# A change to a kernel

A Trainium2 kernel in Tile. Each change is traced through the code before it is run; then its result is given, and at the end why.

## The inputs

From the reference program:

~~~python
D_MODEL = 2048
BATCH = 1
SEQ = 256
DEPTH = 1
DEC_BATCH = 8
DEC_SEQ = 4
PAST_LEN = 2048
PAGE_SIZE = 128
LRU_WIDTH = D_MODEL // 2
LRU_BLOCKS = 8
LRU_BS = LRU_WIDTH // LRU_BLOCKS
LRU_C = 8.0
CONV_W = 4
GLA_HEADS = 4
GLA_DK = D_MODEL // 4 // GLA_HEADS
GLA_DV = D_MODEL // 2 // GLA_HEADS
GLA_RANK = 16
GLA_TAU = 16.0
GLA_CHUNK = 64
MLSTM_HEADS = 4
MLSTM_WIDTH = D_MODEL // 2
MLSTM_DH = MLSTM_WIDTH // MLSTM_HEADS
MLSTM_QKV_BS = 4
MLSTM_NB = MLSTM_WIDTH // MLSTM_QKV_BS
MLSTM_CHUNK = 64
D_FF = 4 * D_MODEL
N_BRANCH = 3
EPS = 1e-6
SPLIT_SIZES = (LRU_WIDTH, GLA_HEADS * GLA_DK, GLA_HEADS * GLA_DK, GLA_HEADS * GLA_DV, GLA_RANK,
               GLA_HEADS * GLA_DV, MLSTM_WIDTH, MLSTM_WIDTH, 2 * MLSTM_HEADS, N_BRANCH * D_MODEL)
D_IN = (LRU_WIDTH + 2 * GLA_HEADS * GLA_DK + 2 * GLA_HEADS * GLA_DV + GLA_RANK
        + 2 * MLSTM_WIDTH + 2 * MLSTM_HEADS + N_BRANCH * D_MODEL)
kernel_name = 'hybrid_rglru_gla_mlstm_decoder_step'
~~~

The reference program's inputs, by name, type and shape:

~~~text
x_prompt: float32 [1, 256, 2048]
x_sample: float32 [8, 4, 2048]
c_prompt: float32 [1, 2048]
c_sample: float32 [8, 2048]
state_lru_h: float32 [1, 8, 1024]
state_lru_conv: float32 [1, 8, 3, 1024]
state_gla: float32 [1, 8, 4, 128, 256]
state_mlstm_C: float32 [1, 8, 4, 256, 256]
state_mlstm_n: float32 [1, 8, 4, 256]
state_mlstm_m: float32 [1, 8, 4]
state_mlstm_conv: float32 [1, 8, 3, 1024]
w_ada: float32 [1, 2048, 12288]
b_ada: float32 [1, 12288]
g_norm1: float32 [1, 2048]
g_norm2: float32 [1, 2048]
w_in: float32 [1, 2048, 12312]
lru_conv_w: float32 [1, 4, 1024]
lru_conv_b: float32 [1, 1024]
lru_w_a: float32 [1, 8, 128, 128]
lru_b_a: float32 [1, 1024]
lru_w_x: float32 [1, 8, 128, 128]
lru_b_x: float32 [1, 1024]
lru_lam: float32 [1, 1024]
gla_w_g2: float32 [1, 16, 512]
gla_b_g: float32 [1, 512]
gla_g_norm: float32 [1, 256]
ml_conv_w: float32 [1, 4, 1024]
ml_conv_b: float32 [1, 1024]
ml_w_q: float32 [1, 256, 4, 4]
ml_w_k: float32 [1, 256, 4, 4]
ml_w_v: float32 [1, 256, 4, 4]
ml_b_if: float32 [1, 8]
ml_g_norm: float32 [1, 256]
w_br_lru: float32 [1, 1024, 2048]
w_br_gla: float32 [1, 1024, 2048]
w_br_ml: float32 [1, 1024, 2048]
w_out: float32 [1, 2048, 2048]
w_ff1: float32 [1, 2048, 8192]
w_ff2: float32 [1, 8192, 2048]
g_final: float32 [2048]
~~~

## The kernel

This version passes the check below. Parts that the changes do not touch are left out, as marked.

~~~python
import math
from contextlib import ExitStack, nullcontext
import concourse.bass as bass
import concourse.tile as tile
from concourse import mybir
from concourse._compat import with_exitstack
F32 = mybir.dt.float32
F32R = mybir.dt.float32r
AF = mybir.ActivationFunctionType
ALU = mybir.AluOpType
AX = mybir.AxisListType
P = 128
D = 2048
KT = D // P
NP = 256
NB = 8
TS = 4
NS = NB * TS
N = NP + NS
EPS = 1e-6
BIG = 3.4028235e38
SH1, SC1, GT1, SH2, SC2, GT2 = range(6)
NPRE = 3
F16 = mybir.dt.float16
BF16 = mybir.dt.bfloat16
I32 = mybir.dt.int32
# ... lines 27 to 33 left out
    off, at = {}, 0
# ... lines 35 to 42 left out
def trunk(ctx, tc, io):
    nc = tc.nc
    PSUM = bass.MemoryType.PSUM
    V, S, G, T, Q = nc.vector, nc.scalar, nc.gpsimd, nc.tensor, nc.sync
    cp = ctx.enter_context(tc.tile_pool(name="cp", bufs=1))
    big = ctx.enter_context(tc.tile_pool(name="big", bufs=1))
    wp = ctx.enter_context(tc.tile_pool(name="wp", bufs=3))
    sp = ctx.enter_context(tc.tile_pool(name="sp", bufs=2))
    pm = ctx.enter_context(tc.tile_pool(name="pm", bufs=4, space=PSUM))
    px = ctx.enter_context(tc.tile_pool(name="px", bufs=2, space=PSUM))
    pi = ctx.enter_context(tc.tile_pool(name="pi", bufs=1, space=PSUM))
    pa = ctx.enter_context(tc.tile_pool(name="pa", bufs=1, space=PSUM))
    ring = ctx.enter_context(tc.tile_pool(name="ring", bufs=1))
    ctx.enter_context(tc.manual_schedule(engines={mybir.EngineType.SP}))
    uid = [0]
    def nm(s):
        uid[0] += 1
        return f"{s}_{uid[0]}"
    def slot(i, dt=F32):
        return big.tile([P, 8, N], dt, tag=f"s{i}", name=nm(f"s{i}"))
    def flat(t):
        return t.rearrange("p a n -> p (a n)")
    def misc():
        return px.tile([P, 512], F32, tag="px", name=nm("px"))
    def longp():
        return pi.tile([P, 512], F32, tag="pi", name=nm("pi"))
    def sc(shape, tag, bufs=2):
        return sp.tile(shape, F32, tag=tag, name=nm(tag), bufs=bufs)
# ... lines 71 to 85 left out
    def row(n):
        return sp.tile([P, N], F32, tag=f"r_{n}", name=nm("row"), bufs=1)
    def t288(dt=F32):
        return sp.tile([P, N], dt, tag="t288", name=nm("t288"), bufs=5)
# ... lines 90 to 98 left out
    at = {"raw": (None,), "hi": (None,), "lo": (None,), "n": 0}
    bufs = {"raw": 3, "hi": 3, "lo": 3}
    def weight_tile(kind):
        i = at[kind][at["n"] % len(at[kind])]
        dt = F32 if kind == "raw" else F32R
        if i is None:
            return wp.tile([P, 1024], dt, tag=kind, name=nm(kind), bufs=bufs[kind])
        if i == "st":
            return sp.tile([P, 1028], dt, tag="st", name=nm("st"), bufs=2)[:, 0:1024]
        return flat(slot(i, dt))[:, 0:1024]
# ... lines 109 to 111 left out
    def stream(w, blk, act, kt, evac, g0=0, width=512, ahead=True, k0=0, kg=2, behind=None):
        nm_t = width // P
        pss = [pm.tile([P, 512], F32, tag="mm", name=nm("mm")) for _ in range(nm_t)]
        for g in range(k0 // kg, kt // kg):
            with tc.high_priority() if ahead else nullcontext():
                raw, hi, lo = (t.rearrange("p (k m) -> p k m", k=kg) for t in weight_tiles())
                Q.dma_start(raw, w[blk, g0 + g].rearrange("p (k m) -> p k m", k=kg))
                pace["hi"] = S.activation(hi, raw, AF.Copy)
                with tc.issue_after(behind.ins) if behind and g == 0 else nullcontext():
                    pace["lo"] = V.tensor_tensor(out=lo, in0=raw, in1=hi.bitcast(F32), op=ALU.subtract)
            def part(m, kk, i):
                k = kg * g + kk
                ps, ms = pss[m][:, :N], slice(m * P, (m + 1) * P)
                xh, xl = act(k)
                w, x = ((hi, xh), (hi, xl), (lo, xh))[i]
                pace["last"] = T.matmul(ps, w[:, kk, ms], x, start=k == k0 and i == 0, stop=k == kt - 1 and i == 2)
            if behind and g == 0:
                for i in range(3):
                    for kk in range(kg):
                        for m in range(nm_t):
                            with tc.issue_after(pace["last"].ins) if pace["last"] else nullcontext():
                                part(m, kk, i)
                yield
                continue
            if behind and g == 1:
                for m in range(nm_t):
                    for kk in range(kg):
                        for i in range(2):
                            with tc.issue_after(pace["last"].ins):
                                part(m, kk, i)
            for m in range(nm_t):
                for kk in range(kg):
                    for i in range(2 if behind and g == 1 else 0, 3):
                        part(m, kk, i)
                if g == kt // kg - 1:
                    with tc.high_priority():
                        evac(m, pss[m][:, :N])
            yield
    pace = {"every": (), "n": 0, "last": None}
    def every(p, skip=0):
        pace.update(every=p.split(), n=-skip)
    def run(gen):
        for _ in gen:
            if pace["every"]:
                if pace["n"] >= 0:
                    step(pace["every"][pace["n"] % len(pace["every"])])
                pace["n"] += 1
            for g in list(side):
                with tc.high_priority(), ExitStack() as behind:
                    for e in ("last", "lo", "hi", "prod"):
                        behind.enter_context(tc.issue_after(pace[e].ins))
                    if next(g, side) is side:
                        side.remove(g)
    side = []
    def beside(g):
        side.append(g)
        return g
    def finish(g):
        while g in side:
            if next(g, side) is side:
                side.remove(g)
    ct, th9 = (t288()[:, 0:KT * 9].rearrange("p (k c) -> p k c", k=KT) for _ in range(2))
    Q.dma_start(ct, io["ct"])
    S.activation(th9, ct, AF.Tanh, scale=0.5)
    V.scalar_tensor_tensor(th9, th9, 1.0, ct, ALU.add, ALU.mult)
    silc = cp.tile([P, KT * 9 + 23], F32, tag="silc", name="silc")
    V.memset(silc[:, KT * 9:], 0.0)
    V.tensor_scalar(silc[:, 0:KT * 9].rearrange("p (k c) -> p k c", k=KT), th9, 0.5, None, ALU.mult)
    def words(a, i, dt):
        return a.bitcast(dt).rearrange("p (a two) -> p a two", two=2)[:, :, i]
    silp = cp.tile([P, KT * 32], BF16, tag="silp", name="silp")
    def silu_parts():
        o = silp.rearrange("p (k c) -> p k c", c=32)
        cols = KT * 9
        r, q = (t288()[:, 0:cols] for _ in range(2))
        G.memset(silp, 0.0)
        c3 = lambda a: a.rearrange("p (k c) -> p k c", k=KT)
        V.tensor_copy(o[:, :, 0:9], c3(words(silc[:, 0:cols], 1, BF16)))
        V.tensor_tensor(out=r, in0=silc[:, 0:cols], in1=words(silc[:, 0:cols], 1, BF16), op=ALU.subtract)
# ... lines 191 to 197 stand in the diff
    def by_feature(ps, h, n):
        t = t288()[:, 0:n]
        V.transpose(t, ps[:, 256 * h:256 * h + n])
        return t.rearrange("p (m c) -> p m c", c=32)
    slots = {"ids": (None,), "n": 1, "queue": Q}
    halves_of = {}
    def raw_tile():
        i = slots["ids"][slots["n"] % len(slots["ids"])]
        slots["n"] += 1
        if i is None:
            return [ring.tile([P, 2048], F32, tag="ag", name=nm("ag"))]
        if i in ("xh", "xl"):
            if i not in halves_of:
                halves_of[i] = flat(big.tile([P, KT, N], F32, tag=i, name=nm(i)))[:, 0:4096].rearrange("p (i m) -> p i m", i=2), [0, 1]
            t, turn = halves_of[i]
            turn.reverse()
            return [t[:, turn[0]]]
        if i == "st":
            return [sp.tile([P, 1028], F32, tag="st", name=nm("st"), bufs=2)[:, 0:1024] for _ in range(2)]
        return [flat(slot(i))[:, 0:2048]]
    def cond_product(name, load, each, cols, stat, finish):
        acc_ = []
        def products(raw, q):
            if not acc_:
                acc_.append(pa.tile([P, 512], F32, tag="pa", name=nm("pa")))
            ps = acc_[0]
            for i in range(each):
                k = each * q + i
                n = each // len(raw)
                views = [raw[i // n][:, cols * (i % n):cols * (i % n) + cols]] if n else raw
                w = cols // len(views)
                for h, v in enumerate(views):
                    v = v.rearrange("p (m j f) -> p j m f", j=4, f=32)
                    for j in range(4):
                        pace["prod"] = T.matmul(ps[32 * j:32 * j + 32, h * w // 4:(h + 1) * w // 4], stat(k), v[:, j],
                                                start=k == 0 and h == 0, stop=k == KT - 1, skip_group_check=True)
        def end():
            hs = range(-(-cols // 1024))
            with tc.high_priority():
                pvs = [by_feature(acc_[0], h, min(256, cols // 4 - 256 * h)) for h in hs]
            for h in hs:
                with tc.high_priority():
                    finish(h, pvs[h])
        n = KT // each
        for q in range(n):
            def ld(q=q):
                raw = raw_tile()
# ... lines 245 to 250 stand in the diff
            e = [[sc([P, 1], "ue", 12) for _ in range(2)] for _ in u]
# ... lines 252 to 259 stand in the diff
                S.activation(c, silp[:, 32 * k:32 * k + 32], AF.Copy, scale=t)
                V.scalar_tensor_tensor(words(w, 0, F16), w, scale, h, ALU.mult, ALU.subtract)
                yield
        def products(u, q):
            if not acc_:
                acc_.append(pa.tile([P, 512], F32, tag="pa", name=nm("pa")))
            ps = acc_[0]
            for _ in u[1]:
                pass
            for i, (w, h, c) in enumerate(u[0]):
                a = 0 if each == 2 else 256 * i
                for n, v in enumerate((h, words(w, 0, F16))):
                    v = v.rearrange("p (m j f) -> p j m f", j=4, f=32)
                    for j in range(4):
                        pace["prod"] = T.matmul(ps[32 * j:32 * j + 32, a:a + 256], c, v[:, j], start=q == i == n == 0,
                                                stop=q == KT // each - 1 and n == 1, skip_group_check=True)
        def end():
            for h in range(3 - each):
                with tc.high_priority():
                    pv = by_feature(acc_[0], h, 256)
                    o = sc([P, 8, 9], "cor")
                    V.tensor_tensor(out=o, in0=pv[:, :, 9:18], in1=pv[:, :, 18:27], op=ALU.add)
                    V.tensor_tensor(out=pv[:, :, 0:9], in0=pv[:, :, 0:9], in1=o, op=ALU.add)
                    finish(h, pv)
        for q in range(KT // each):
            def ld(q=q):
# ... lines 286 to 292 stand in the diff
    def ada_finish(kind, n=8):
        def finish(h, pv):
            r = slice(n * h, n * h + n)
            o = mod[:, kind, r, :]
            V.tensor_tensor(out=o, in0=pv[:, :, 0:9], in1=bada[:, kind, r].unsqueeze(2).to_broadcast([P, n, 9]), op=ALU.add)
            if kind in (SC1, SC2):
                gg = Pm("g1" if kind == SC1 else "g2")
                V.scalar_tensor_tensor(o, o, 1.0, gg[:, r].unsqueeze(2).to_broadcast([P, n, 9]), ALU.add, ALU.mult)
        return finish
    wada = {k: io["wada"][i] for i, k in enumerate((SH1, GT1, SH2, SC2, GT2))}
    def silu_c(k):
        return silc[:, 9 * k:9 * k + 32]
    def ada(kind):
        def load(raw, k):
            if len(raw) == 2:
                for h in range(2):
                    slots["queue"].dma_start(raw[h], wada[kind][h, k])
            else:
                slots["queue"].dma_start(raw[0].rearrange("p (h m) -> p h m", h=2), wada[kind][:, k].rearrange("h p m -> p h m"))
        return cond_product(kind, load, 1, 2048, silu_c, ada_finish(kind))
    def ada_half(name, kind, h, parts=False):
        def load(raw, q):
            for i, r in enumerate(raw):
                n = 2 // len(raw)
                a = 2 * q + n * i
                slots["queue"].dma_start(r.rearrange("p (k m) -> p k m", k=n), wada[kind][h, a:a + n].rearrange("k p m -> p k m"))
        if parts:
            return cond_parts(name, load, 2, lambda _, pv: ada_finish(kind)(h, pv))
        return cond_product(name, load, 2, 1024, silu_c, lambda _, pv: ada_finish(kind)(h, pv))
    def ada_quarter(name, h):
        def load(raw, q):
            n = 2048 // len(raw)
            for i, r in enumerate(raw):
                Q.dma_start(r, io["wsc"][h, q, :, n * i:n * i + n])
        return cond_product(name, load, 4, 512, silu_c, lambda _, pv: ada_finish(SC1, 4)(h, pv))
    def shift_product(dst, nb):
        def load(raw, k):
            slots["queue"].dma_start(raw[0][:, 0:512 * nb].rearrange("p (b m) -> p b m", b=nb),
                        io["win"][B_Q:B_Q + nb, k // 2, :, 512 * (k % 2):512 * (k % 2) + 512].rearrange("b p m -> p b m"))
        def add(h, o):
            n = o.shape[1]
            while h and shifts[0] in side:
                yield
            for m in range(n):
                d = dst[h][:, m, 0:NP]
                V.tensor_scalar(d, d, o[:, m, 0:1], None, ALU.add)
                yield
            d = smp(dst[h])[:, 0:n]
            G.tensor_tensor(out=d, in0=d, in1=o[:, :, 1:9].unsqueeze(3).to_broadcast([P, n, NB, TS]), op=ALU.add)
        def end(h, pv):
            o = sc([P, 8, 9], "cor")[:, 0:pv.shape[1]]
            V.tensor_copy(o, pv[:, :, 0:9])
            shifts.append(beside(add(h, o)))
        return cond_product("cor", load, 1, 512 * nb, lambda k: modf[:, (SH1 * KT + k) * 9:(SH1 * KT + k) * 9 + 32], end)
    done = set()
    held = []
    shifts = []
    def units():
        for h in range(4):
            yield from ada_quarter(f"sc{h}", h)
        yield from ada_half("sh0", SH1, 0)
        yield from ada_half("sh1", SH1, 1)
        yield from shift_product((qk, vv), NPRE)
# ... lines 356 to 362 stand in the diff
    also = {}
    def load_one():
        u = next(left, None)
        if u:
            held.append((u[0], u[1](), u[2], u[3]))
    late = []
    def evaluate():
        while late:
            late.pop()()
    def visit(n=99):
        evaluate()
        for _ in range(min(n, len(held))):
            name, raw, products, end = held.pop(0)
            products(raw)
            if end:
                done.add(name)
                if name == "gt0":
                    late.append(end)
                else:
                    end()
    def step(cs):
        for c in cs:
            if c == "L":
                load_one()
            elif c == "E":
                evaluate()
            elif c == "C":
                with tc.issue_after(pace["hi"].ins), tc.issue_after(pace["lo"].ins):
                    next((0 for u in held if len(u[1]) == 2 and next(u[1][1], 1) is None), 0)
            elif c in "VF":
                with tc.high_priority(), tc.issue_after(pace["last"].ins):
                    visit(4 if c == "F" else 99)
            elif c in also:
                also[c]()
    def drain(n):
# ... lines 398 to 404 stand in the diff
            return
        sq = t288()
        pace["sq"] = S.activation(sq, x, AF.Square)
        if k < KT - 3:
            G.tensor_tensor(out=s, in0=s, in1=sq, op=ALU.add)
            sq = s
        elif k == KT - 3:
            pair.append(sq)
        elif k == KT - 2:
            V.tensor_tensor(out=sq, in0=sq, in1=pair.pop(), op=ALU.add)
        if k in (KT - 4, KT - 2, KT - 1):
            pace["sum"] = T.matmul(ps[:, :N], ones, sq, start=k == KT - 4, stop=k == KT - 1)
    pair = []
    def sumsq_last(ps, x, k, s):
        sq = s if k == 0 else t288()
        pace["sq"] = S.activation(sq, x, AF.Square)
        if 0 < k < KT - 4:
            G.tensor_tensor(out=s, in0=s, in1=sq, op=ALU.add)
        else:
            pair.append(sq)
        if k == KT - 1:
            with tc.issue_after(pace["last"].ins):
                for i, q in enumerate(pair):
                    T.matmul(ps[:, :N], ones, q, start=i == 0, stop=i == 4)
    def inv_sqrt(r, src, **ka):
        with tc.high_priority():
            t = t288()
            V.transpose(t, src)
            c = sc([P, N // 32], "rsc", 1)
            S.activation(c, t[:, 0:N:32], AF.Sqrt, **ka)
            V.reciprocal(c, c)
            V.transpose(r.rearrange("p (a b) -> p a b", b=32), c.unsqueeze(2).to_broadcast([P, N // 32, 32]))
        return r
    def rstd_of(ps):
        return inv_sqrt(row("lf"), ps[:, :N], bias=eps, scale=1.0 / D)
    def smp(a):
        return a[..., NP:N].rearrange("p k (b t) -> p k b t", b=NB)
    def split(dst_h, dst_l, src):
        n = src.shape[1]
        step = 2 if len(src.shape) == 3 else n
        for a in range(0, n, step):
            r = slice(a, min(a + step, n))
            S.activation(dst_h[:, r], src[:, r], AF.Copy)
            V.tensor_tensor(out=dst_l[:, r], in0=src[:, r], in1=dst_h[:, r].bitcast(F32), op=ALU.subtract)
    def halves(a, b):
        return lambda k: a[:, k, :] if k < 8 else b[:, k - 8, :]
    xa, xb = slot(0), slot(1)
    xin = halves(xa, xb)
    for i in range(2):
        S.dma_start(xa[:, 2 * i:2 * i + 2, :], io["x"][:, 2 * i:2 * i + 2, :])
    xh = big.tile([P, KT, N], F32R, tag="xh", name="xh1")
    xl = big.tile([P, KT, N], F32R, tag="xl", name="xl1")
    ps = longp()
    def act1(k):
        return xh[:, k, :], xl[:, k, :]
    win = io["win"]
    def to_slot(dst, base):
        def f(m, p):
            S.copy(dst[:, base + m, :], p)
        return f
    slots.update(ids=(2, 3, 4, 5, 6, 7, None, "st"), n=0)
    for u in range(4):
        load_one()
    for u in range(4):
        sq = t288()
        S.activation(sq, xin(u), AF.Square)
        with tc.issue_after(pace["prod"].ins) if u else nullcontext():
            pace["sum"] = T.matmul(ps[:, :N], ones, sq, start=u == 0, stop=False)
        with tc.issue_after(pace["sum"].ins):
            visit(1)
    qk, vv = slot(8), slot(9)
    def pair_of(k):
        t = (xa, xb)[k // 8]
        return t[:, k % 8:k % 8 + 2, :], slice(k, k + 2)
    def samples(x, r, kind, op, V=V):
        xs, h = x[:, :, NP:N], xh[:, r, NP:N]
        V.tensor_tensor(out=smp(x), in0=smp(x), in1=mod[:, kind, r, 1:9].unsqueeze(3).to_broadcast([P, 2, NB, TS]), op=op)
        V.tensor_copy(h, xs)
        return V.tensor_tensor(out=xl[:, r, NP:N], in0=xs, in1=h.bitcast(F32), op=ALU.subtract)
    def scale(k, order=None):
        def then(i):
            if order is not None:
# ... lines 487 to 496 left out
        for i in range(2):
            f = mod[:, SC1, k + i, 0:1]
            with now(A):
                then(S.activation(xh[:, k + i, 0:NP], x[:, i, 0:NP], AF.Copy, scale=f))
            with now(W):
                l = then(V.scalar_tensor_tensor(xl[:, k + i, 0:NP], x[:, i, 0:NP], f, xh[:, k + i, 0:NP].bitcast(F32), ALU.mult, ALU.subtract))
# ... lines 503 to 507 left out
        V.tensor_tensor(out=x[:, :, NP:N], in0=x[:, :, NP:N], in1=rs[:, NP:N].unsqueeze(1).to_broadcast([P, 2, NS]), op=ALU.mult)
    def shift(k):
        x, r = pair_of(k)
        samples(x, r, SH1, ALU.add)
        for i in range(2):
            f = mod[:, SH1, k + i, 0:1]
            S.activation(xh[:, k + i, 0:NP], x[:, i, 0:NP], AF.Identity, bias=f)
            V.scalar_tensor_tensor(xl[:, k + i, 0:NP], x[:, i, 0:NP], f, xh[:, k + i, 0:NP].bitcast(F32), ALU.add, ALU.subtract)
# ... lines 516 to 522 left out
        V.tensor_tensor(out=d, in0=d, in1=rs.unsqueeze(1).to_broadcast([P, 4, N]), op=ALU.mult)
# ... lines 524 to 572 left out
    also.update(X=more_x, N=norm_part)
# ... lines 574 to 577 left out
    every(". . LL L LV XNN L L LX LN FNLL XL LNNF LL L L FL L L LF LL LL LL FLL")
# ... lines 579 to 586 left out
    every("L FL L L . V" + " L L L L . V" * 3)
    slots.update(ids=(5, 3, 6, 7, None, 0), n=0, queue=G)
# ... lines 589 to 595 left out
    def conv(x, y, w, b, state, cout, scr, tiles=range(8)):
        w = w.rearrange("p (k j) -> p k j", k=8)
        f = flat(scr)
# ... lines 599 to 620 left out
    def lru():
# ... lines 622 to 628 left out
        S.activation(e, e, AF.Exp, scale=-1.0)
        V.tensor_scalar(s, e, 2.0, None, ALU.add)
        V.reciprocal(s, s)
        V.tensor_tensor(out=s, in0=s, in1=e, op=ALU.mult)
        V.tensor_tensor(out=z, in0=s, in1=s, op=ALU.mult)
# ... lines 634 to 639 left out
        V.tensor_tensor(out=a_, in0=a_, in1=s, op=ALU.mult)
# ... lines 641 to 652 left out
        wa = flat(wax)[:, 0:1024].rearrange("p (n d) -> p n d", n=8)
        wx = flat(wax)[:, 1024:2048].rearrange("p (n d) -> p n d", n=8)
        G.dma_start(flat(wax)[:, 0:2048], io["lruw"])
        yield from conv(lx, uc, Pm("lcw"), Pm("lcb"), "lst", "o_lconv", slot(1), range(4, 8))
# ... lines 657 to 680 left out
        st = sc([P, 8, NB], "lh0", 1)
        V.tensor_tensor(out=st, in0=aa[:, :, NP:N:TS], in1=Pm("h0").rearrange("p (k b) -> p k b", k=8), op=ALU.mult)
        V.tensor_tensor(out=thi[:, :, NP:N:TS], in0=thi[:, :, NP:N:TS], in1=st, op=ALU.add)
# ... lines 684 to 686 left out
        for h in range(8):
            r = slice(h * N, (h + 1) * N)
            V.tensor_tensor_scan(flat(hh)[:, r], flat(aa)[:, r], flat(thi)[:, r], 0.0, ALU.mult, ALU.add)
# ... lines 690 to 695 left out
        ylru.extend([slot(0, F32R), slot(1, F32R)])
# ... lines 697 to 706 left out
    for b in range(2):
        run(stream(win, B_LRU + b, act1, KT, to_slot(lx, 4 * b)))
        if b == 0:
            lru_ = beside(lru())
            wn = sp.tile([P, 1028], F32, tag="st", name=nm("st"), bufs=2)[:, 0:512].rearrange("p (k c) -> p k c", k=KT)
            Q.dma_start(wn, io["wsm"].rearrange("p (k c) -> p k c", k=KT))
    whole_x.append(lx)
    drain("cor")
    visit()
    every("")
    sm = cp.tile([P, N], F32, tag="sm", name="sm")
    with tc.high_priority(), tc.issue_after(pace["prod"].ins):
        p = misc()
        for i in range(4):
            for n, t in enumerate((xh, xl)):
# ... lines 722 to 724 left out
        S.copy(sm, p[:, :N])
# ... lines 726 to 732 left out
    every("L L L L V . . .")
    slots.update(ids=(6, 7, "st", None), n=0)
# ... lines 735 to 748 left out
        V.tensor_tensor(out=dst, in0=src.unsqueeze(1).to_broadcast([P, 4, NS]), in1=C("head").unsqueeze(2).to_broadcast([P, 4, NS]), op=ALU.mult)
# ... lines 750 to 761 left out
        V.tensor_tensor(out=dst[1], in0=src, in1=dst[0].bitcast(F32), op=ALU.subtract)
# ... lines 763 to 776 left out
        V.tensor_tensor(out=dst, in0=t[0], in1=t[1], op=ALU.add)
# ... lines 778 to 784 left out
        V.tensor_tensor(out=t[:, 1], in0=r, in1=t[:, 0].bitcast(F32), op=ALU.subtract)
# ... lines 786 to 791 left out
        V.tensor_tensor(out=z[:, a], in0=z[:, a], in1=p[:, :N].unsqueeze(1).to_broadcast([P, 2, N]), op=ALU.mult)
# ... lines 793 to 799 left out
    def gla():
        kk_, g_cs, ee = slot(3), slot(4), slot(5)
        wg2 = flat(kk_)[:, 4 * N:4 * N + 512]
# ... lines 803 to 807 left out
        for h in range(4):
            p = misc()
            T.matmul(p[:, :N], wg2[:, h * P:(h + 1) * P], sm, start=True, stop=True)
# ... lines 811 to 816 left out
        V.tensor_tensor(out=g_cs[:, 0:4], in0=g_cs[:, 0:4], in1=ee[:, 0:4], op=ALU.subtract)
# ... lines 818 to 827 left out
        V.tensor_tensor(out=dp, in0=csp[:, :, :, 63:64].to_broadcast([P, 4, 4, 64]), in1=csp, op=ALU.subtract)
        css, ds_ = smp(cs), smp(d_)
        V.tensor_tensor(out=ds_, in0=css[:, :, :, 3:4].to_broadcast([P, 4, NB, TS]), in1=css, op=ALU.subtract)
# ... lines 831 to 838 left out
        S.activation(d_, d_, AF.Exp, scale=TAU)
        kd = kk_[:, 0:4, :]
        V.tensor_tensor(out=kd, in0=ke, in1=d_, op=ALU.mult)
        yield
        V.tensor_tensor(out=ke, in0=ke, in1=ee[:, 4:8], op=ALU.mult)
        vtf = flat(slot(4))
# ... lines 845 to 865 left out
        V.tensor_tensor(out=asb, in0=p[:, P:P + NS], in1=C("slo"), op=ALU.max)
        V.scalar_tensor_tensor(asb, C("slo"), -1.0, asb, ALU.mult, ALU.min)
        yield
        kdt = [flat(kk_)[:, a:a + 1024].rearrange("p (t m) -> p t m", t=2) for a in (4 * N, 0)]
# ... lines 870 to 880 left out
        bb = flat(slot(9))
# ... lines 882 to 896 left out
        for h in range(5):
            if h < 4:
                st = sp.tile([P, 1028], F32, tag="st", name=nm("st"), bufs=2)[:, 0:1024].rearrange("p (c e) -> p c e", c=4)
                pu = misc(), misc()
                for c in range(4):
                    u = pu[c // 2][:, 256 * (c % 2):256 * (c % 2) + 256]
                    T.matmul(u, kdt[c % 2][:, c // 2, h * P:(h + 1) * P], vt[:, c // 2, h * 256:h * 256 + 256], start=True, stop=True)
                    if c == 0:
                        S.copy(st[:, 0], u)
                    else:
                        V.scalar_tensor_tensor(st[:, c], st[:, c - 1], dec[:, h, c:c + 1], u, ALU.mult, ALU.add)
                G.dma_start(io["o_gla_p"][:, h], st[:, 3])
                sts[h] = st
# ... lines 910 to 924 left out
        kv = flat(slot(3, F32R))
# ... lines 926 to 936 left out
        tiles, vxs, pos = {}, {}, {}
# ... lines 938 to 942 left out
        def load(n):
            tiles[n] = sp.tile([P, 1028], F32, tag="st", name=nm("st"), bufs=2)
            G.dma_start(tiles[n][:, 0:1024], io["gla"][n])
        def values(h, half):
            if half == 0:
                vxs[h] = flat(slot((4, 8)[h % 2], F32R))[:, 0:2048].rearrange("p (b e) -> p b e", b=NB)
# ... lines 949 to 976 left out
        def result(h):
            if h == 0:
                y.extend([slot(8, F32R), slot(3, F32R)])
            scaled_rows(y, oT, rhl, h)
        at = {}
# ... lines 982 to 989 left out
        def roots():
            inv_sqrt(rs, head_sums(sq), bias=eps, scale=1.0 / 256)
            rhl.extend(row_parts(slot(4, F32R), rs))
# ... lines 993 to 1009 left out
        yield from steps(at)
        ygla.extend(y)
    visit()
    acc = (slot(6), slot(7))
    mrg, ygla, yml, gla_ = [], [], [], []
    def merge(br, y, w):
        for b in range(4):
            if br == 0 and b == 2:
                visit()
                slots.update(ids=(None,), n=0)
                every("L . V . . .", skip=5)
            if br == 0:
                gt = acc[b // 2][:, 4 * (b % 2):4 * (b % 2) + 4, :]
            elif br == 1:
                gt = ring.tile([P, 2048], F32, tag="ag", name=nm("ag"))[:, 0:4 * N].rearrange("p (k n) -> p k n", k=4)
# ... lines 1025 to 1031 left out
            if br == 1 and b == 0:
                finish(gla_[0])
                slots.update(ids=("st",), n=0)
                silu_parts()
                every("L . V . L . V . . . L . . CC CC V" + 40 * " .")
            if br == 2 and b == 0:
                finish(ml_)
                mrg.extend([slot(0, F32R), slot(1, F32R), slot(2, F32R), slot(3, F32R)])
# ... lines 1040 to 1053 left out
    slots.update(ids=(None, 7), n=0)
    every("L L V . . .")
    merge(0, ylru, io["wbl"])
    gates_ = {}
    def gates():
        lf, gc, ar, mr, rt = (row(n) for n in ("lf", "gc", "ar", "mr", "rt"))
        one, big_ = resets(row("rr"), 0.0, 1.0, NP), None
        def gate_rows(i):
# ... lines 1062 to 1064 left out
            T.matmul(p[:, :N], sel, sm, start=True, stop=True)
# ... lines 1066 to 1071 left out
        S.activation(rt, rt, AF.Exp, scale=-1.0)
        S.activation(rt, rt, AF.Ln, bias=1.0)
        yield
        V.tensor_tensor(out=lf, in0=lf, in1=rt, op=ALU.subtract)
        V.tensor_tensor_scan(gc, one, lf, 0.0, ALU.mult, ALU.add)
        yield
        V.tensor_tensor(out=ar, in0=ar, in1=gc, op=ALU.subtract)
# ... lines 1079 to 1082 left out
        V.tensor_tensor(out=rt[:, NP:N:TS], in0=ar[:, NP:N:TS], in1=m0, op=ALU.max)
# ... lines 1084 to 1086 left out
        V.tensor_tensor(out=gm, in0=gc, in1=mr, op=ALU.add)
# ... lines 1088 to 1093 left out
        S.activation(xr, gm, AF.Exp, scale=-1.0)
# ... lines 1095 to 1098 left out
        V.tensor_tensor(out=bt(rt[:, NP:N]), in0=bt(ar[:, NP:N]), in1=mrs[:, :, 3:4].to_broadcast([P, NB, TS]), op=ALU.subtract)
# ... lines 1100 to 1103 left out
        V.tensor_tensor(out=bt(srow[:, 2, :]), in0=m0.unsqueeze(2).to_broadcast([P, NB, TS]), in1=mrs, op=ALU.subtract)
# ... lines 1105 to 1109 left out
        V.tensor_tensor(out=srow, in0=srow, in1=eye.unsqueeze(1).to_broadcast([P, 3, NS]), op=ALU.mult)
        scol = sc([P, 3], "scol", 1)
        V.tensor_reduce(out=scol, in_=srow, axis=AX.X, op=ALU.add)
        csm = sc([P, 4, NB], "csm", 1)
        V.tensor_tensor(out=csm, in0=csr.unsqueeze(1).to_broadcast([P, 4, NB]), in1=C("hsel").unsqueeze(2).to_broadcast([P, 4, NB]), op=ALU.mult)
# ... lines 1115 to 1125 left out
        gates_.update(mr=mr, xr=xr, scol=scol, csb=csb, col=col)
# ... lines 1127 to 1131 left out
    visit()
    every("")
    def mlstm():
        mc = slot(5)
        yield from conv(mx, mc, Pm("mcw"), Pm("mcb"), "mst", "o_mconv", slot(1))
# ... lines 1137 to 1143 left out
        e0 = flat(slot(2))
# ... lines 1145 to 1148 left out
        V.tensor_tensor(out=w4, in0=Pm("wk4").rearrange("p (n c d) -> p n c d", n=8, c=4),
                        in1=Pm("wq").rearrange("p (n d) -> p n d", n=8).unsqueeze(2).to_broadcast([P, 8, 4, 4]), op=ALU.mult)
        V.tensor_reduce(out=wqk, in_=w4, axis=AX.X, op=ALU.add)
# ... lines 1152 to 1161 left out
        vt = flat(slot(1))[:, 0:2056].rearrange("p (t h e) -> p t h e", t=2, h=4)
        kt = flat(slot(9))[:, 0:2048].rearrange("p (t h e) -> p t h e", t=2, h=4)
# ... lines 1164 to 1214 left out
        S.activation(psb, psb, AF.Exp, scale=-1.0)
        V.tensor_tensor(out=psb, in0=psb, in1=C("smask"), op=ALU.mult)
# ... lines 1217 to 1230 left out
        V.tensor_tensor(out=qt.rearrange("p (h i) -> p h i", h=4), in0=p[:, 0:256].rearrange("p (h i) -> p h i", h=4),
                        in1=cib.unsqueeze(2).to_broadcast([P, 4, 2 * NS]), op=ALU.mult)
        V.transpose(e0[:, 2048:2304], qt)
        V.tensor_tensor(out=psb, in0=psb, in1=pc[:, 0:NS], op=ALU.mult)
# ... lines 1235 to 1239 left out
        for h in range(4):
# ... lines 1241 to 1257 left out
            if h % 2 == 0:
                cst = sp.tile([P, 1028], F32, tag="st", name=nm("st"), bufs=2)
# ... lines 1260 to 1285 left out
        kv = flat(slot(1, F32R))
# ... lines 1287 to 1289 left out
        V.tensor_tensor(out=vn, in0=C("head").unsqueeze(2).to_broadcast([P, 4, NB]), in1=C("bcol").unsqueeze(1).to_broadcast([P, 4, NB]), op=ALU.mult)
        r4 = flat(slot(4, F32R))
# ... lines 1292 to 1294 left out
        s9 = flat(slot(9))
# ... lines 1296 to 1299 left out
        tiles, vxs, pos = {}, {}, {}
# ... lines 1301 to 1308 left out
        def load(n):
            i = n % 4
            tiles[n] = sp.tile([P, 1028], F32, tag="st", name=nm("st"), bufs=2) if i < 2 else s9[:, 1028 * (i - 2):1028 * (i - 1)]
            G.dma_start(tiles[n], io["mC"][n])
        def values(h, half):
            if half == 0:
                vxs[h] = flat(slot((2, 4)[h % 2], F32R))[:, 0:2048].rearrange("p (b e) -> p b e", b=NB)
# ... lines 1316 to 1334 left out
        def update(n):
            h, q = n // 4, n % 4
            s4 = tiles[n].rearrange("p (b d e) -> p b d e", b=2, d=2)
            for i in range(2):
                b = 2 * q + i
                pu = misc().rearrange("p (d e) -> p d e", d=2)
                for d in range(2):
                    T.matmul(pu[:, d], kp[:, h, d * P:(d + 1) * P], vxs[h][:, b, :], start=True, stop=True)
                for d in range(2):
                    s = s4[:, i, d, 0:256]
                    V.scalar_tensor_tensor(s, s, csb[:, h, b:b + 1], pu[:, d], ALU.mult, ALU.add)
                s = s4[:, i, :, 256]
                V.scalar_tensor_tensor(s, s, csb[:, h, b:b + 1], pnb[:, h, :, b], ALU.mult, ALU.add)
        def store(n):
            S.dma_start(io["o_C_s"][n], tiles[n])
        def gather(h):
            gather_tokens(nT, h, pos[h])
            p = misc()
            r = slice(32 * h, 32 * h + 32)
            T.matmul(p[r, 0:NS], pos[h][:, 256:257].to_broadcast([P, NS]), eye, start=True, stop=True)
            V.tensor_copy(den[r, NP:N], p[r, 0:NS])
        def head(h):
            squares(sq[h], nT[:, 2 * h:2 * h + 2])
            for e in range(2):
                o = nT[:, 2 * h + e, :]
                V.tensor_scalar(o, o, mn[:, e:e + 1], None, ALU.mult)
        at = {}
        def do(s, f, *a):
            at.setdefault(s, []).append(lambda: f(*a))
        def pair(k):
            return 5 + 3 * k
        do(0, part, kp, k2, 0, K_LO)
        do(0, part, vp, v2, 0, V_LO)
        do(1, part, kp, k2, 1, K_LO)
        do(1, part, vp, v2, 1, V_LO)
        do(2, ends)
        do(2, values, 0, 0)
        do(3, values, 0, 1)
        for h in range(4):
            e = pair(2 * h + 1)
            do(e + (3 if h < 3 else 2), gather, h)
            do(e + (4 if h < 3 else 3), head, h)
        for k in range(8):
            s = pair(k)
            do(s, inter, 2 * k)
            do(s, inter, 2 * k + 1)
            for i in range(2):
                n = 2 * k + i
                do(s + i, update, n)
                do(s + i + 1, store, n)
                do(s + i - 3, load, n)
        for h in range(1, 4):
            do(pair(2 * h) - 3, values, h, 0)
            do(pair(2 * h) - 1, values, h, 1)
        def last():
            S.activation(den, den, AF.Abs)
            V.tensor_tensor(out=den, in0=den, in1=xr, op=ALU.max)
            V.scalar_tensor_tensor(den, den, EPS, den, ALU.mult, ALU.mult)
        def roots():
            r = row("gc")
            V.scalar_tensor_tensor(r, head_sums(sq), 1.0 / 256, den, ALU.mult, ALU.add)
            rs.extend(row_parts(slot(2, F32R), inv_sqrt(r, r)))
        do(e + 3, last)
        do(e + 4, roots)
        yield from steps(at)
        while not mos:
            yield
        mo = mos[0]
        y = slot(8, F32R), slot(9, F32R)
        for h in range(4):
            a = slice(2 * h, 2 * h + 2)
            V.scalar_tensor_tensor(nT[:, a], mo[:, a], 1.0, nT[:, a], ALU.add, ALU.mult)
            scaled_rows(y, nT, rs, h)
            yield
        yml.extend(y)
    mos = []
    ml_ = beside(mlstm())
    merge(1, ygla, io["wbg"])
    slots.update(ids=(None,), n=0, queue=Q)
    every("L . . CC CC V" + 12 * " .", skip=10)
    mo = slot(3)
    for b in range(2):
        def ev_mo(m, p, b=b):
            S.activation(mo[:, 4 * b + m, :], p, AF.Tanh, scale=0.5)
        run(stream(win, B_MO + b, act1, KT, ev_mo))
    mos.append(mo)
    visit()
    slots.update(ids=(None, "st", 5), n=0)
# ... lines 1423 to 1430 stand in the diff
    pss = longp()
    ssum = row("gc")
    def act_m(k):
        return mrg[k // 8][:, k % 8, :], mrg[2 + k // 8][:, k % 8, :]
    def resid(x, z, kind, k):
        V.scalar_tensor_tensor(x[:, 0:NP], z[:, 0:NP], mod[:, kind, k, 0:1], x[:, 0:NP], ALU.mult, ALU.add)
        t = sc([P, NS], "rs_t", 2)
        bc = [P, NB, TS]
# ... lines 1439 to 1445 stand in the diff
            G.tensor_scalar(f[:, i, 0:NP], x[:, i, 0:NP], mod[:, SC2, 4 * b + i, 0:1], None, ALU.mult)
        G.tensor_tensor(out=smp(f), in0=smp(x), in1=mod[:, SC2, 4 * b:4 * b + 4, 1:9].unsqueeze(3).to_broadcast([P, 4, NB, TS]), op=ALU.mult)
    for b in range(4):
        def ev_o(m, p, b=b):
            k = 4 * b + m
            x = x2[k // 8][:, k % 8, :]
            resid(x, p, GT1, k)
            if k == KT - 1:
                with tc.high_priority(), tc.issue_after(pace["last"].ins):
                    visit(4)
                with tc.issue_after(pace["prod"].ins):
                    sumsq(pss, x, k, ssum)
                with tc.high_priority(), tc.issue_after(pace["sum"].ins):
                    visit()
            else:
                sumsq(pss, x, k, ssum)
# ... lines 1462 to 1468 stand in the diff
    every("")
    scaled(3)
    rs = rstd_of(pss)
    xh2 = big.tile([P, KT, N], F32R, tag="xh", name="xh2")
    xl2 = big.tile([P, KT, N], F32R, tag="xl", name="xl2")
    with tc.high_priority():
        for k in range(KT):
            f = row(("ar", "mr")[k % 2])
            E = V if k < 2 else G
            h, l, sh = xh2[:, k, :], xl2[:, k, :], mod[:, SH2, k, 0:1]
            V.tensor_tensor(out=f, in0=xf[k // 8][:, k % 8, :], in1=rs, op=ALU.mult)
            S.activation(h[:, 0:NP], f[:, 0:NP], AF.Identity, bias=sh)
            fs = f[:, NP:N].rearrange("p (b t) -> p b t", b=NB)
            E.tensor_tensor(out=fs, in0=fs, in1=mod[:, SH2, k, 1:9].unsqueeze(2).to_broadcast([P, NB, TS]), op=ALU.add)
            S.activation(h[:, NP:N], f[:, NP:N], AF.Copy)
            V.scalar_tensor_tensor(l[:, 0:NP], f[:, 0:NP], sh, h[:, 0:NP].bitcast(F32), ALU.add, ALU.subtract)
            E.tensor_tensor(out=l[:, NP:N], in0=f[:, NP:N], in1=h[:, NP:N].bitcast(F32), op=ALU.subtract)
    facc = (slot(6), slot(7))
    pss = None
    def ff1(hb):
        hh, hl = slot(hb % 2, F32R), slot(2 + hb % 2, F32R)
        for b in range(2):
            def ev(m, p, b=b):
                r = t288()
                S.activation(r, p, AF.Relu)
                G.tensor_tensor(out=r, in0=r, in1=r, op=ALU.mult)
                i = 4 * b + m
                split(hh[:, i, :], hl[:, i, :], r)
            run(stream(io["wf1"], 2 * hb + b, ahead=hb + b > 0, act=lambda k: (xh2[:, k, :], xl2[:, k, :]), kt=KT, evac=ev))
        return hh, hl
    def ff2(hb, h):
        for b in range(4):
            def ev(m, p, b=b):
                k = 4 * b + m
                a = facc[k // 8][:, k % 8, :]
                if hb == 0:
                    S.copy(a, p)
                    return
                x = x2[k // 8][:, k % 8, :]
                if hb < 7:
                    V.tensor_tensor(out=a, in0=a, in1=p, op=ALU.add)
                    if hb == 6:
                        resid(x, a, GT2, k)
                    return
                resid(x, p, GT2, k)
                sumsq_last(pss, x, k, ssum)
                if k < KT - 4:
                    S.activation(x, x, AF.Copy, scale=Pm("gf")[:, k:k + 1])
            run(stream(io["wf2"], b, lambda k: (h[0][:, k, :], h[1][:, k, :]), 8, ev, g0=4 * hb))
    h = ff1(0)
    at.update(raw=(None, None, 8))
    slots.update(ids=(9, None, "st"), n=0)
    every("E L . L . L . . C C C C C C C C C C C C V . .")
    for hb in range(8):
        hn = ff1(hb + 1) if hb < 7 else None
        if hb == 6:
            drain("gt1")
        if hb == 7:
            pss = longp()
            ssum = row("gc")
        ff2(hb, h)
        h = hn
    with tc.issue_after(pace["sq"].ins):
        for k in range(12, 14):
            x = x2[1][:, k - 8, :]
            S.activation(x, x, AF.Copy, scale=Pm("gf")[:, k:k + 1])
    rs = rstd_of(pss)
    for i, (a, b) in enumerate(((0, 1), (1, 3), (3, 6), (6, 8), (8, 11), (11, 14), (14, 16))):
        t = x2[a // 8][:, a % 8:(b - 1) % 8 + 1, :]
        with tc.high_priority():
            if b <= 14:
                V.tensor_tensor(out=t, in0=t, in1=rs.unsqueeze(1).to_broadcast([P, b - a, N]), op=ALU.mult)
            else:
                for k in range(a, b):
                    x = x2[1][:, k - 8, :]
                    V.scalar_tensor_tensor(x, x, Pm("gf")[:, k:k + 1], rs, ALU.mult, ALU.mult)
            (Q, S)[i % 2].dma_start(io["o_y"][:, a:b, :], t)
OUTS = {"o_y": (P, KT, N), "o_lh": (P, 8, 9), "o_lconv": (P, 8, 27), "o_mconv": (P, 8, 27), "o_gla_p": (P, 4, 256),
        "o_gla_s": (8, P, 1024), "o_C_p": (2, P, 1028), "o_C_s": (16, P, 1028), "o_m": (P, 9)}
def _consts():
    import numpy as np
    p = np.arange(P)
    f = np.float32
    c = {}
    i = np.arange(NS)
    c["bcol"] = (p[:, None] % 32) // TS == np.arange(NB)[None]
    sm = ((p[:, None] % 32) // TS == i[None] // TS) & (p[:, None] % TS <= i[None] % TS)
    c["smask"] = sm
    c["ident"] = p[:, None] == p[None]
    c["eye"] = p[:, None] % 32 == i[None]
    c["slo"] = np.where(sm, -BIG, 0.0)
    gm = (p[:, None] // 64 == p[None] // 64) & (p[:, None] <= p[None])
    c["glo"] = np.where(gm, -BIG, 0.0)
    c["causal"] = p[:, None] <= p[None]
    c["bdm"] = np.repeat((p[:, None] // 4 == np.arange(32)[None])[:, :, None], 4, 2).reshape(P, 128)
    c["hsel"] = p[:, None] == 32 * np.arange(4)[None]
    c["head"] = p[:, None] // 32 == np.arange(4)[None]
    c["half"] = p[:, None] // 64 == np.arange(2)[None]
    return np.concatenate([np.asarray(c[n], dtype=f) for n, _ in CONSTS], 1)
def kernel(**inputs):
    import numpy as np
    import concourse.bacc as _bacc
    from concourse.bass_utils import run_bass_kernel_spmd as _run
    I = {k: np.asarray(v) for k, v in inputs.items()}
    def pack(w, width=512):
        k, m = w.shape
        n = 1024 // width
        return np.ascontiguousarray(w.reshape(k // (n * P), n, P, m // width, width).transpose(3, 0, 2, 1, 4)).reshape(
            m // width, k // (n * P), P, 1024)
    def fm(v):
        v = v.reshape(v.shape[:-1] + (-1, P))
        return np.moveaxis(np.moveaxis(v, -1, 0), -1, 1)
    def flat(v):
        return v.reshape(v.shape[0], -1)
    wi = I["w_in"][0]
    win = np.concatenate([wi[:, 0:3072], wi[:, 3088:6160], wi[:, 6168:]], 1)
    wsm = np.concatenate([wi[:, 6160:6168].reshape(D, 2, 4).transpose(0, 2, 1).reshape(D, 8), wi[:, 3072:3088], np.zeros((D, 8), np.float32)], 1)
    c = np.concatenate([I["c_prompt"], I["c_sample"]], 0)
    def rows(v):
        return np.repeat(np.moveaxis(v, -1, 0), 32, 0).reshape(P, -1)
    bif = I["ml_b_if"][0]
    p = {
        "lcw": fm(I["lru_conv_w"][0]), "lcb": fm(I["lru_conv_b"][0]), "mcw": fm(I["ml_conv_w"][0]), "mcb": fm(I["ml_conv_b"][0]),
        "ba": fm(I["lru_b_a"][0]), "bx": fm(I["lru_b_x"][0]), "lam": fm(I["lru_lam"][0]),
        "g1": fm(I["g_norm1"][0]), "g2": fm(I["g_norm2"][0]), "gf": fm(I["g_final"]), "bg": fm(I["gla_b_g"][0]),
        "gn": fm(I["gla_g_norm"][0]), "mn": fm(I["ml_g_norm"][0]), "bada": fm(I["b_ada"][0]),
        "h0": fm(I["state_lru_h"][0]),
        "bi": rows(bif[0:4]), "bf": rows(bif[4:8]), "m0": rows(I["state_mlstm_m"][0]),
# ... lines 1597 to 1600 left out
    par = np.concatenate([flat(p[n]) for n, _ in PARAMS], 1)
    x = np.concatenate([I["x_prompt"].reshape(NP, D), I["x_sample"].reshape(NS, D)], 0)
    mC = np.concatenate([I["state_mlstm_C"][0], I["state_mlstm_n"][0][..., None]], -1)
    arrays = {
        "lst": np.ascontiguousarray(flat(fm(I["state_lru_conv"][0]))), "mst": np.ascontiguousarray(flat(fm(I["state_mlstm_conv"][0]))),
        "wg2": np.tile(np.pad(I["gla_w_g2"][0], ((8, 8), (0, 0))), (4, 1)),
        "x": np.ascontiguousarray(fm(x)), "ct": np.ascontiguousarray(fm(c)), "par": np.ascontiguousarray(par), "con": _consts(),
        "wada": np.ascontiguousarray(I["w_ada"][0].reshape(KT, P, 6, 2, 1024)[:, :, [SH1, GT1, SH2, SC2, GT2]].transpose(2, 3, 0, 1, 4)),
# ... lines 1609 to 1640 left out
~~~

## The check

Each version is built for the chip and then run in the instruction-level simulator with its race detector on. The run must end, and the outputs must be finite and agree with the reference within bounds. A version can fail by a data race, a semaphore race, a deadlock, NaN or inf, wrong values, a read of memory that it has not written, or a refusal by the build. The simulator fills memory that was never written with NaN and refuses most reads of bytes that still belong to an earlier tile. Tile gives a tile its slot at its first write; tiles of one tag take their slots in the order in which the code first writes them, while other ready work may be reordered; a deadlock over slots is found when the kernel is built. The race detector takes semaphore waits and drains, with what follows from them, as order. Queue order serves between TensorE's matmuls and transposes, except in the row-tile case below; on another engine it does not order a compute instruction's write after an earlier compute instruction's read, whatever the distance. It also counts as data races, when nothing orders them, two engines on one PSUM bank and 32-partition quadrant, reads included; two matmuls from different row tiles of one tiling mode into one bank and quadrant; and two Pool instructions in which different Q7 cores both read or both write the same 16 partitions, the cores being counted from each operand's start partition. A wait on an engine's compute instruction covers its earlier compute instructions. Most reads of SBUF or PSUM bytes last written under another tensor's name are refused, padding included.

## Change 1, to the kernel above

~~~diff
--- before.py
+++ after.py
@@ -191,7 +191,6 @@
         V.tensor_copy(o[:, :, 9:18], c3(words(r, 1, BF16)))
         V.tensor_tensor(out=q, in0=r, in1=words(r, 1, BF16), op=ALU.subtract)
         V.tensor_copy(o[:, :, 18:27], c3(q))
-        V.tensor_scalar(silp, silp, 2.0 ** -14, None, ALU.mult)
     mod = cp.tile([P, 6, KT, 9], F32, tag="mod", name="mod")
     modf = mod.rearrange("p j k c -> p (j k c)")
     bada = Pm("bada").rearrange("p (j k) -> p j k", j=6)
@@ -245,6 +244,15 @@
                 load(raw, q)
                 return raw
             yield name, ld, lambda raw, q=q: products(raw, q), end if q == n - 1 else None
+    high = {"ids": (None,), "n": 0}
+    def high_tile():
+        i = high["ids"][high["n"] % len(high["ids"])]
+        high["n"] += 1
+        if i is None:
+            return sp.tile([P, 2048], F16, tag="uh", name=nm("uh"), bufs=3)
+        if "xl" not in high:
+            high["xl"] = flat(big.tile([P, KT, N], F32, tag="xl", name=nm("xl")))[:, 0:4096].bitcast(F16)
+        return high["xl"][:, 2048 * i:2048 * i + 2048]
     def cond_parts(name, load, each, finish):
         acc_ = []
         def parts(u, ks):
@@ -252,8 +260,8 @@
             for (w, h, c), (t, scale) in zip(u, e):
                 S.activation(h, w, AF.Abs, accum_out=t)
                 V.tensor_scalar(t.bitcast(I32), t.bitcast(I32), 0x7F800000, None, ALU.bitwise_and)
-                V.tensor_scalar(t, t, 2.0 ** -100, None, ALU.max)
-                V.tensor_scalar(scale.bitcast(I32), t.bitcast(I32), -1, 268 << 23, ALU.mult, ALU.add)
+                V.tensor_scalar(t, t, 2.0 ** -86, 2.0 ** -14, ALU.max, ALU.mult)
+                V.tensor_scalar(scale.bitcast(I32), t.bitcast(I32), -1, 254 << 23, ALU.mult, ALU.add)
                 yield
             for (w, h, c), (t, scale), k in zip(u, e, ks):
                 S.activation(h, w, AF.Copy, scale=scale)
@@ -286,7 +294,7 @@
                 raw = raw_tile()
                 load(raw, q)
                 w = raw if len(raw) == 2 else [raw[0][:, 0:1024], raw[0][:, 1024:2048]]
-                h = sp.tile([P, 2048], F16, tag="uh", name=nm("uh"), bufs=3)
+                h = high_tile()
                 u = [(w[i], h[:, 1024 * i:1024 * i + 1024], sp.tile([P, 32], BF16, tag="uc", name=nm("uc"), bufs=6)) for i in range(2)]
                 return u, parts(u, [each * q + (i if each == 2 else 0) for i in range(2)])
             yield name, ld, lambda u, q=q: products(u, q), end if q == KT // each - 1 else None
@@ -356,7 +364,8 @@
         yield from ada(GT1)
         for h in range(2):
             yield from ada_half(f"sj{h}", SH2, h, h == 1)
-        yield from ada(SC2)
+        for h in range(2):
+            yield from ada_half(f"sm{h}", SC2, h, h == 1)
         for h in range(2):
             yield from ada_half(f"gt{h}", GT2, h, h == 1)
     left = units()
@@ -398,7 +407,8 @@
         while n not in done:
             if not held:
                 load_one()
-            visit()
+            names = [u[0] for u in held]
+            visit(len(names) - names[::-1].index(n) if n in names else 99)
     def sumsq(ps, x, k, s):
         if k == 0:
             S.activation(s, x, AF.Square)
@@ -1423,8 +1433,9 @@
     every("L L . . L CC CC CC CC CC CC V . . . L L L CC CC CC CC CC CC V" + 3 * " . . . L L L V", skip=4)
     merge(2, yml, io["wbm"])
     visit()
-    slots.update(ids=("xh", "xh", 8, 9, None, "st", "xl", "xl", 8, 9, None, "st", "xh", "xh", "xl", "xl"), n=0)
-    every("L L L L L L L L . V . . ." + " L L ." * 4 + 20 * " .", skip=3)
+    slots.update(ids=("xh", "xh", 8, 9, None, "st", 6, 7, "xh", "xh", 8, 9, "xl", "xl", None, "st"), n=0)
+    high.update(ids=(None, None, None, 0, 1, 2, 3, None), n=0)
+    every("L L . L CC LCC CC LCC CC LCC CC LCC F LCC CC LCC CC LCC CC LCC CC LF . . L L . L L . . ." + 20 * " .")
     x2 = (slot(4), slot(5))
     for i in range(4):
         S.dma_start(x2[i // 2][:, 4 * (i % 2):4 * (i % 2) + 4, :], io["x"][:, 4 * i:4 * i + 4, :])
@@ -1439,7 +1450,7 @@
         V.tensor_tensor(out=t.rearrange("p (b t) -> p b t", b=NB), in0=z[:, NP:N].rearrange("p (b t) -> p b t", b=NB),
                         in1=mod[:, kind, k, 1:9].unsqueeze(2).to_broadcast(bc), op=ALU.mult)
         V.tensor_tensor(out=x[:, NP:N], in0=x[:, NP:N], in1=t, op=ALU.add)
-    xf = (slot(6), slot(7))
+    xf = []
     def scaled(b):
         x, f = (t[b // 2][:, 4 * (b % 2):4 * (b % 2) + 4, :] for t in (x2, xf))
         for i in range(4):
@@ -1462,7 +1473,8 @@
             if k == KT - 4:
                 S.activation(sc([P, 1], "warm", 1), ssum[:, 0:1], AF.Sqrt)
         if b == 3:
-            drain(SC2)
+            drain("sm1")
+            xf.extend((slot(6), slot(7)))
             for i in range(3):
                 scaled(i)
         run(stream(io["wout"], b, act_m, KT, ev_o))
~~~

### Trace

1. The diff in order.
   - `silu_parts` drops the multiply of `silp` (cp pool, BF16) by 2^-14.
   - New `high`/`high_tile`: serves either an sp "uh" tile (3 bufs) or a slice of one cached big tile, tag "xl" (pool bufs=1), kept in `high["xl"]`.
   - `parts`: scale constants on `t` and `scale` change (2^-86, 2^-14, 254).
   - `ld` in `cond_parts` calls `high_tile()`.
   - `units`: `ada(SC2)` (16 loads) becomes `sm0` (8, product) and `sm1` (8, parts).
   - `drain`: bounded `visit`.
   - Before the `wout` streams: new slot ids, `high.update(...)`, new `every` string.
   - `xf` starts empty; it is filled with slots 6 and 7 after `drain("sm1")`.

2. Scaling. Let the masked value have exponent field e. Before, `t` = max(2^(e-127), 2^-100), field f, scale field 268 - f. Now `t` is max(.., 2^-86)·2^-14, field e-14 in the common case, and the scale field is 254 - (e-14) = 268 - e. The scale is the same. Then `S.activation(c, silp..., scale=t)` carries the 2^-14 that `silp` lost. The floor is 2^-86·2^-14 = 2^-100, field 27, scale field 227, finite. The integer step works on multiples of 2^23, with a few significant bits, so fp32 arithmetic is exact. Values hold.

3. Which units are loaded where? A parts generator yields 2 + 2 = 4 times per unit, so 12 C's serve three units. `merge(2)`'s string, as far as its 14 L's go if each of four blocks gives 8 + 4 stream yields (the body of `merge` is left out), has 6 L's with C's and then 8 without. That fits six units of `sj1` and eight of `sm0`. The `wout` string then has 16 L's: eight of `sm1`, eight of `gt0`. The FF string, `"E L . L . L . . C C ..."`, starts with E, the late evaluation kept for `gt0`, and its 12 C's per three L's fit `gt1`, which is parts. The exact split rests partly on unseen lines, so the finding below is also tested without it.

4. Raw slots in `wout`. With that split `sm1` gets xh, xh, 8, 9, None, st, 6, 7, and `gt0` gets xh, xh, 8, 9, xl, xl, None, st. Do slots 6 and 7 clash with `xf`? `xf.extend((slot(6), slot(7)))` is run after `drain("sm1")`, so those tiles are first written after the raw ones in code order; `scaled` is called only after the extend. `scaled`'s `zip`-like generator reads `xf` at the call. No index error. Does `acc` (older slots 6 and 7) still have readers? `merge(2)` precedes the loads. Closed.

5. `drain`. With `held` = some `sm1` units then `gt0` units, `names[::-1].index("sm1")` gives the count behind the last one, so the visit stops at the last `sm1`. If `sm1`'s end is not held yet, held empties and `load_one` runs on the next trip. It terminates once the last `sm1` unit is visited, which adds the name. `sm0`'s finish writes `mod[:, SC2, 0:8]`, `sm1`'s writes 8:16, through `ada_finish(kind)(h, pv)`. Complete for `SC2`.

6. High slots in `wout`. `high` has ids (None, None, None, 0, 1, 2, 3, None), n=0. `sm1`'s eight calls: units 0 to 2 take "uh"; unit 3 makes `big.tile(..., tag="xl")`, called A here, and caches it; units 3 to 6 take A's four slices of 2048 F16, i.e. 4·4096 = 16384 bytes of its 18432; unit 7 takes "uh". The preceding holder of the tag is `xl1`, whose last readers are the `act1` streams of `B_MO` and of `merge(2)`. A can get its slot after those.

7. What comes on tag "xl" after A? In `gt0`, `raw_tile` for `"xl"` makes a second tile through `halves_of`, called B. Then `xl2 = big.tile(... tag="xl", name="xl2")` for the FF input. The pool has bufs=1, so B's first write (a DMA on Q) needs A released, and `xl2` needs B released. A's release depends on every accessor of A. If A were used only by `sm1`, its last accessors would be `sm1`'s matmuls, and this would go through.

8. Is A used again? `high_tile` is also called by `gt1`, whose parts are issued in the FF phase. The change has no further `high.update`; the FF setup only has `at.update(raw=(None, None, 8))` and `slots.update(ids=(9, None, "st"), n=0)`. `n` stands at 8 after `sm1`, so `gt1`'s calls take 8 % 8 = 0: None, None, None, 0, 1, 2, 3, None. At `gt1` unit 3, `"xl" not in high` is false, so the cached A is returned, though B and `xl2` have been created since. `gt1`'s `S.activation(h, w, AF.Abs, accum_out=t)` then writes A, and its matmuls read A. Any eight consecutive calls cover all residues mod 8, so a different split of the loads does not avoid this.

9. Follow it. A's release now waits for `gt1` units 3 to 6. `gt1` unit 3's Abs reads `w`, loaded on `slots["queue"]`, which is Q, in the FF phase. SP is under `manual_schedule`, so Q keeps code order: B's DMA for `gt0`, the remaining `wout` weights, the `wf1` and `wf2` weights, then `gt1`'s loads. B's DMA cannot get the slot until A is released; `gt1` unit 3's load stands behind it on SP. That is a cycle: B's first write → A's release → `gt1` unit 3 → its load → behind B's DMA. Even without B, `xl2`'s first write needs A released, the `ff1` matmuls need `xl2`, and the three-buffer `raw`/`hi`/`lo` rings stop the Q weight loads before `gt1`'s load. No order of ready work helps.

10. Remaining places. Bank "pa" (bufs=1) is used in turn by `sm0`, `sm1`, `gt0`, `gt1`, each started with `start` on its first product. "uh" and the big tags do not grow, so space is unchanged. C on held units: `len(u[1]) == 2` with a raw "st" product list would call `next` on a tile, but `sm1`'s units stand ahead of `gt0`'s, and `gt0`'s "st" is its last load, after the C's. Closed.

11. Weighing. The scale, drain and slot 6/7 changes hold. The cached `high["xl"]` reused by `gt1` after later tiles of a one-buffer tag is certain, and it leads to a slot cycle that the build would find before any data is read. The less likely form is a refusal of the stale tile. The forecast is a deadlock.

Verdict before the run: it deadlocks (chance of passing: 6 in 100).

### Result

The version deadlocked.

~~~text
DeadlockException: Deadlock detected!
Tile xl_1669_12162 (needed by I-12163, InstDMACopy from kernel.py::326) is waiting for a slot of tag 'xl' of pool 'big' (bufs=1); all of that tag's slots are held by xl_1525_11185.
If the tiles on a line above must be live at the same time, raise bufs= for their tag or give some of them another tag.
  line 1634, in kernel: with tile.TileContext(nc, schedule_with_timeline_sim=True) as tc:
~~~

## Trying a fix

Steps 8 and 9 found this fault. The held `xl_1525_11185` is the tile cached in `high["xl"]`, kept live by `gt1`; the waiting `xl_1669_12162`, whose first write is I-12163, is the `halves_of` tile of `gt0`. `high` must serve only "uh" tiles again for `gt1`.

~~~diff
--- before.py
+++ after.py
@@ -1531,4 +1531,5 @@
     at.update(raw=(None, None, 8))
     slots.update(ids=(9, None, "st"), n=0)
+    high.update(ids=(None,), n=0)
     every("E L . L . L . . C C C C C C C C C C C C V . .")
     for hb in range(8):
~~~

The cached tile then ends with the matmuls of `sm1`, visited by step 22 of the `wout` string, before `gt0` asks for "xl" at step 25; `xl2` comes after that. `gt1` returns to three "uh" buffers for three units per visit, as before the change, and no space is added. The risk left is a race or a slot wait in the new `wout` order, which the deadlock hid. Chance of passing: 85 in 100.

The patched version passed the check.

The run confirms that the deadlock is gone and that no race or wrong value stood behind it in the patched version, which was not run on a chip. The patch cures the fault: the cached tile has no use after `sm1`. It gives up the "xl" slices for the parts of `gt1` only, and keeps them for `sm1`. The steps 22 and 25 named before the run rest on the split of step 3, and so on left-out lines of `merge`. Dropping the cached entry before `gt1` would not do, since `xl2` needs the slot in the FF phase.

## Why change 1 failed

A slot of a bufs=1 tag passes on only when every use of its tile is done. So a tile that is created once and kept must have no use that waits, through data, a slot or a queue kept in code order, for the first write of the tag's next tile. The rule follows from the stated check, the pool's `bufs=1` and the message. Before the change, all parts used "uh", where each load created a new tile.

On a chip. The build stops while the instructions are being ordered, so no program exists and nothing reaches a chip.

The trace in hindsight. Step 8 decided it: `n` at 8, 8 % 8 = 0, and the cached tile returned although later "xl" tiles exist. Steps 6, 7 and 9 hold in what they supply: holder, waiter and cycle.

Step 9 is false in one detail: "the `wf1` and `wf2` weights, then `gt1`'s loads". In `"E L . L . L . . ..."` the first three L's fall in `ff1(1)`, before any `wf2` load. Unit 3, at step index 24 (from 0) after 16 yields of `ff1(1)`, lies inside `ff2(0)`. The cycle stands.

Step 3's split leaned on left-out lines of `merge`; step 8's residue argument made it needless. The alternative of step 11, a refusal of the stale tile, did not come first, and the patched version removes its source too.

To carry over. When a change caches a tile of a bufs=1 tag behind a rotating id list, check which later callers still draw from that list, and whether another tile of the tag is created between the cached tile's uses.
